# A change to a kernel

A Trainium2 kernel in raw Bass. Each change is traced through the code before it is run; then its result is given, and at the end why.

## The inputs

From the reference program:

~~~python
D_MODEL = 1024
BATCH = 1
SEQ = 512
DEPTH = 1
HEAD_DIM = 64
DSA_HEADS = 8
DIFF_HEADS = 4
DIFF_DIM = 64
IDX_HEADS = 8
IDX_DIM = 64
TOPK_MAX = 256
D_FF = 4 * D_MODEL
ROPE_THETA = 10000.0
EPS = 1e-6
Q_BLOCK = 128
NEG = -1e30
DSA_W = DSA_HEADS * HEAD_DIM
DIFF_W = DIFF_HEADS * 2 * DIFF_DIM
MIX_W = DSA_W + DIFF_W
IN_SIZES = (DSA_W, DSA_W, DSA_W,
            IDX_HEADS * IDX_DIM, IDX_DIM, IDX_HEADS,
            DIFF_W, DIFF_W, DIFF_W)
IN_COLS = int(sum(IN_SIZES))
SPLIT_POINTS = tuple(int(v) for v in np.cumsum(IN_SIZES)[:-1])
f32 = jnp.float32
N_HEADS_ATTN = 8
N_KV_HEADS = 2
HEAD_DIM_ATTN = 64
ATTN_GROUP = N_HEADS_ATTN // N_KV_HEADS
WINDOW = 128
ATTN_BLOCK = WINDOW
N_REL_BUCKETS = 32
REL_MAX_DISTANCE = 128
N_HEADS_MLSTM = 4
HEAD_DIM_MLSTM = 128
MLSTM_CHUNK = 64
CONV_WIDTH = 5
ATTN_Q_W = N_HEADS_ATTN * HEAD_DIM_ATTN
ATTN_KV_W = N_KV_HEADS * HEAD_DIM_ATTN
MLSTM_W = N_HEADS_MLSTM * HEAD_DIM_MLSTM
MLSTM_GATE_W = 2 * 2 * N_HEADS_MLSTM
def setup_inputs(seed=0):
    out = dict(first_inputs(seed))
    for name, value in second_inputs(seed + 1).items():
        if name != "x":
            out[name + "_2"] = value
    return out
def setup_inputs(seed=0):
    import zlib
    import numpy as np
    out = dict(_drawn_inputs(seed))
    spreads = {}
    factors = {'g_post_mix': 2.721,
     'g_pre_mlp': 2.857,
     'g_post_mlp': 2.903,
     'lambda_q1': 8.0,
     'norm1_g_2': 8.0,
     'attn_q_gain_2': 8.0,
     'attn_k_gain_2': 8.0,
     'attn_sink_2': 8.0,
     'rel_bias_table_2': 2.926,
     'mlstm_conv_b_2': 64.0,
     'mlstm_out_gain_2': 8.0,
     'merge_b_2': 8.0,
     'norm2_g_2': 4.714,
     'b_router_group_2': 5.27,
     'b_router_expert_2': 7.163}
    for name, (base, spread) in spreads.items():
        noise = np.random.default_rng([zlib.crc32(name.encode()), seed]).standard_normal(out[name].shape)
        drawn = base * np.exp(spread * noise) if base else spread * noise
        out[name] = __import__('jax').numpy.asarray(drawn.astype(out[name].dtype))
    for name, factor in factors.items():
        out[name] = (out[name] * factor).astype(out[name].dtype)
    return out
~~~

## The kernel

This version passes the check below. Parts that the changes do not touch are left out, as marked.

~~~python
import math
from contextlib import ExitStack
import numpy as np
import concourse.bass as bass
from concourse import mybir
F32 = mybir.dt.float32
I32 = mybir.dt.int32
ALU = mybir.AluOpType
ACT = mybir.ActivationFunctionType
AX = mybir.AxisListType
P = 128
D = 1024
SEQ = 512
NT = SEQ // P
# ... lines 15 to 27 left out
MROWS = 36
# ... lines 29 to 36 left out
QA2, KVA2, QM, KM, VM, OM, GM, MG = 0, 512, 768, 1280, 1792, 2304, 2816, 2832
def build(nc, io, out):
    ctx = ExitStack()
    with ctx:
# ... lines 41 to 44 left out
        ps = ctx.enter_context(nc.psum_tensor("ps", [P, 8, 512], F32))
        W = sb("W", [P, 6 * 4096])
        ring = [W[:, s * 4096:(s + 1) * 4096] for s in range(2)]
        R = W[:, 2 * 4096:]
# ... lines 49 to 101 left out
        qT = R[:, 11280:13328].rearrange("p (c t) -> p c t", c=4)
        kdup = R[:, 13328:14352].rearrange("p (g t) -> p g t", g=2)
        va2 = R[:, 14352:14864].rearrange("p (i c) -> p i c", i=NT)
# ... lines 105 to 113 left out
        rows = yT[0:MROWS, 0:4, :]
        one_row = yT[0:MROWS, 4, :]
        zero_row = yT[0:MROWS, 5, :]
        selr = yT[0:MROWS, 6:8, :].rearrange("p a (r m) -> p (a r) m", m=P)
# ... lines 118 to 120 left out
        colsb = gw[3].rearrange("p (q i r) -> p q i r", q=2, i=NT)
# ... lines 122 to 131 left out
        gqk = sb("gqk", [P, 2])
# ... lines 133 to 165 left out
        r_gm, r_low, r_v1, r_v2, r_dv, r_x2 = (work(NT) for _ in range(6))
        r_gd, r_ge, r_eq4, r_hg = (work(NT, NG) for _ in range(4))
        r_e, r_e2, r_eq8, r_h1, r_h2 = (work(NT, EPG) for _ in range(5))
        r_sel = work(NT, EPG, NG)
        r_rank, r_row = work(NT, NE), work(NT, NE)
        r_ov, r_cum, block_start = work(NE), work(NE), work(BLOCKS)
        more = cbuf[:, 1088:1088 + NE * (NBLK - 1)].rearrange("p (e k) -> p e k", e=NE)
        j_ex = smb[0:1, 3, 0:MAXJOBS]
        r_rows = work(2, NT)
        r_blk = work(2 * NT)
        place_hot = cbuf[:, 1280:1280 + 2 * NT * BLK].rearrange("p (n r) -> p n r", n=2 * NT)
        block_tok, from_block = (cbuf[:, a:a + 2 * NT * BLOCKS].rearrange("p (n b) -> p n b", n=2 * NT)
                                 for a in (1280 + 2 * NT * P, 1280 + 2 * NT * (P + BLOCKS)))
        j_le = smb[0:1, 2, 0:MAXJOBS * NE].rearrange("p (j e) -> p j e", e=NE)
        xs = mix[:, 0:2, :]
        ys = mix[:, 2:4, :]
        xsT = yTw[:, 0:16 * BLK].rearrange("p (s k t) -> p s k t", s=2, k=KT)
        hTa = yTw[:, 1536:1792].rearrange("p (k t) -> p k t", k=4)
        hTb = yTw[:, 1792:1920].rearrange("p (k t) -> p k t", k=4)
        sga, sgb = yTw[64:128, 1920:2432], yTw[64:128, 2432:2688]
        hida, hidb = yTw[64:128, 2688:3200], yTw[64:128, 3200:3456]
        yg = [hT[:, :, :].rearrange("p (a c) t -> p a (c t)", a=4), expert_w[0][0].rearrange("p (a c) -> p a c", a=4)]
        h_dram = nc.dram_tensor("h_scratch", (SEQ, D), F32, kind="Internal").ap()
        y_dram = nc.dram_tensor("y_scratch", (ROWS, D), F32, kind="Internal").ap()
        l_dram = nc.dram_tensor("bias_scratch", (8, P, 512), F32, kind="Internal").ap()
        w1, w2 = io["w_in"][0], io["w_in_2"][0]
        def cols_of(w, a, n):
            return w[:, a:a + n].rearrange("(k p) c -> p k c", p=P)
        chunks = [cols_of(w1, a, n) for a, n in
                  ((QI, 512), (KI, 72), (QD, 512), (KD, 512), (VD, 512), (QA, 512), (KA, 512), (VA, 512))]
        C_WO = len(chunks)
        chunks += [cols_of(io["w_out"][0], 512 * h, 512) for h in range(2)]
        C_UP = len(chunks)
# ... lines 199 to 205 stand in the diff
            return ring[c % 2][:, 0:k * n].rearrange("p (k n) -> p k n", k=k)
        def gates_view(c):
            return ring_view(c, KT, 272)[:, :, 256:272]
        def kv_view(c):
            return ring_view(c, KT, 272)[:, :, 0:256]
        const_ready = sem("const_ready")
        zero_ready = sem("zero_ready")
        x_load = [sem(f"x_load{i}") for i in range(NT)]
        small_load = sem("small_load")
        gb_load = sem("gb_load")
        gain_load, vecs_done, vecs_taken = sem("gain_load"), sem("vecs_done"), sem("vecs_taken")
        ring_load = [sem(f"ring_load{s}") for s in range(2)]
        branch_load, gates_load = sem("branch_load"), sem("gates_load")
        up_prod, up_kept, up_read, u_out = sem("up_prod"), sem("up_kept"), sem("up_read"), sem("u_out")
        w_sums, t_sums = sem("w_sums"), sem("t_sums")
        down_prod, down_kept, down_read = sem("down_prod"), sem("down_kept"), sem("down_read")
        dv = sem("dv")
        ac = sem("ac")
        sumsq_done, std_done = sem("sumsq_done"), sem("std_done")
        turn_src, turn_done, turn_evac = sem("turn_src"), sem("turn_done"), sem("turn_evac")
        proj_done = sem("proj_done")
        swap_done, rope_done = sem("swap_done"), sem("rope_done")
        val_done, wi_done, ki_dup = sem("val_done"), sem("wi_done"), sem("ki_dup")
        idx_done, relu_done, comb_done = sem("idx_done"), sem("relu_done"), sem("comb_done")
        lam_dot, lam_exp = sem("lam_dot"), sem("lam_exp")
        score_done, masked, negmax = sem("score_done"), sem("masked"), sem("negmax")
        exp_done, diff_done = sem("exp_done"), sem("diff_done")
        probT_done, pt_ready, pv_done = sem("probT_done"), sem("pt_ready"), sem("pv_done")
        o_sq, o_ss, o_std, o_evac = sem("o_sq"), sem("o_ss"), sem("o_std"), sem("o_evac")
        y_done, x_ready = sem("y_done"), sem("x_ready")
        ysumsq, ystd = sem("ysumsq"), sem("ystd")
        gates_raw, gate_abs, gate_rows = sem("gates_raw"), sem("gate_abs"), sem("gate_rows")
        conv_in, conv_done, qk_ready = sem("conv_in"), sem("conv_done"), sem("qk_ready")
        vone_done = sem("vone_done")
        vext_done, va2_done, sig_done = sem("vext_done"), sem("va2_done"), sem("sig_done")
        sq_done, ssb_done, hstd_done, qkn_done, kdup_done = (
            sem("sq_done"), sem("ssb_done"), sem("hstd_done"), sem("qkn_done"), sem("kdup_done"))
# ... lines 243 to 245 left out
        grow_done, grow_evac, scan_done, gcol_done, acol_ready, em_ready = (
            sem("grow_done"), sem("grow_evac"), sem("scan_done"), sem("gcol_done"), sem("acol_ready"),
            sem("em_ready"))
        mb_done, nmd_done, wexp_done, qk_done, sw_done, num_done, hsum_done = (
            sem("mb_done"), sem("nmd_done"), sem("wexp_done"), sem("qk_done"), sem("sw_done"),
            sem("num_done"), sem("hsum_done"))
        msq_done, mss_done, mstd_done, mnorm_done = sem("msq_done"), sem("mss_done"), sem("mstd_done"), sem("mnorm_done")
        gate_sig, u_done = sem("gate_sig"), sem("u_done")
        logits_done, r_exp, r_exp_done = sem("logits_done"), sem("r_exp"), sem("r_exp_done")
        h_store = [sem(f"h_store{s}") for s in range(2)]
        sel_ready, rank_done, slots_ready, y_zero = (
            sem("sel_ready"), sem("rank_done"), sem("slots_ready"), sem("y_zero"))
        wr_load, masks_ready = sem("wr_load"), sem("masks_ready")
        fetches = sem("fetches")
        idT_done, ids_ready, job_ready = sem("idT_done"), sem("ids_ready"), sem("job_ready")
        wg_load = [sem(f"wg_load{s}") for s in range(2)]
        wu_load = [sem(f"wu_load{s}") for s in range(2)]
        wd_load = [sem(f"wd_load{s}") for s in range(2)]
        gather = [sem(f"gather{s}") for s in range(2)]
        y_store = [sem(f"y_store{s}") for s in range(2)]
        idcol_ready = sem("idcol_ready")
        EXPERT = ("xt", "xT", "gua", "gub", "silua", "silub", "hida", "hidb", "hta", "htb", "hTa", "hTb",
                  "downa", "downb", "ysa", "ysb")
        ex = {n: sem(f"ex_{n}") for n in EXPERT}
        ov = {n: sem(f"over_{n}") for n in ("wg", "wu", "wd", "id", "gather", "store", "free")}
        y_gather = [[sem(f"y_gather{c}_{i}") for i in range(NT)] for c in range(2)]
        add_done, out_store = sem("add_done"), sem("out_store")
        G1 = [("rope", 0, c, qiT[:, c, :]) for c in range(4)]
        G1 += [("ki", 1, 0, kiT), ("rope", 2, 0, qdT[:, 0, :])]
        N_IDX_FROM = len(G1)
        G1 += [("wi", 2, 0, None)]
        G1 += [("rope", 2, c, qdT[:, c, :]) for c in range(1, 4)]
        G1 += [("rope", 3, c, kdT[:, c, :]) for c in range(4)]
        G1 += [("val", 4, i, vd[:, i, :]) for i in range(NT)]
        for chunk, dst in ((5, qaT), (6, kaT)):
            G1 += [("rope", chunk, c, dst[:, c, :]) for c in range(4)]
# ... lines 282 to 290 stand in the diff
        def bank2(g):
            n = g - len(G1)
            return 4 + n % 4 if n < BESIDE else 4 + n % 2
        IDX = [(i, h) for i in range(1, NT) for h in range(8)]
        def idx_part(g):
            n = 3 * (g - N_IDX_FROM)
            return list(enumerate(IDX))[n:n + 3] if n >= 0 else []
        IDX_END = N_IDX_FROM + len(IDX) // 3
        units = []
        for i in range(NT):
            w = (i + 1) * P
            cm = cmask[:, 512 - w:512]
            diffs, topks = [], []
            for h in range(4):
                maps = [(qdT[64 * c:64 * c + 64, h, i * P:(i + 1) * P], kdT[64 * c:64 * c + 64, h, 0:w], cm)
                        for c in range(2)]
                diffs.append(dict(maps=maps, w=w, k0=0, v=vd, vc=(h * P, (h + 1) * P), oc=(h * P, (h + 1) * P),
                                  kind="diff", tile=i, h=h, g=2 * i, dc=16 * i + 2 * h, last=h == 3, scale=HD ** -0.5))
            for h in range(8):
                r = 64 * (h % 2)
                m = cm if i == 0 else dmask[:, i - 1, 0:w]
                topks.append(dict(maps=[(qaT[r:r + 64, h // 2, i * P:(i + 1) * P], kaT[r:r + 64, h // 2, 0:w], m)],
                                  w=w, k0=0, v=va, vc=(h * HD, (h + 1) * HD), oc=(h * HD, (h + 1) * HD), g=2 * i + 1,
                                  kind="topk", tile=i, h=h, dc=16 * i + 8 + h, last=h == 7, scale=HD ** -0.5))
            for h in range(4):
                units += [diffs[h], topks[h]]
            units += topks[4:]
        N_UNITS1 = len(units)
        for n in range(NT):
            lo, hi = max(0, n - 1), min(NT, n + 2)
            for h in range(8):
                r, off = 64 * (h % 2), (lo - n + 1) * P
                w = (hi - lo) * P
                kv = h // 4
                units.append(dict(maps=[(qT[r:r + 64, h // 2, n * P:(n + 1) * P], kdup[r:r + 64, kv, lo * P:hi * P],
                                         bias[:, h, off:off + w])],
                                  w=w, k0=lo, v=va2, vc=(kv * HD, (kv + 1) * HD), oc=(h * HD, (h + 1) * HD),
                                  kind="window", tile=n, h=h, g=2 * NT + n, dc=16 * NT + 8 * n + h, last=h == 7,
                                  scale=1.0))
# ... lines 330 to 341 left out
        def beside(a):
            n, last = len(G2) - BESIDE, len(PAIRS) + 1
            return range(BESIDE + n * min(a, last) // last, BESIDE + n * min(a + 1, last) // last)
        MAPS = m
        chunk_done = {}
        for g, it_ in enumerate(G1 + G2):
            chunk_done[it_[1]] = (proj_done, g + 1)
        for half in range(2):
            chunk_done[C_WO + half] = (y_done, 4 * (half + 1))
            for br_ in range(2):
                chunk_done[C_MERGE + 3 * half + br_] = (proj_done, len(G1) + len(G2) + 8 * half + 4 * (br_ + 1))
# ... lines 353 to 373 left out
        def _(sp):
            for i in range(NT):
                sp.dma_start(x[:, i, :], io["x"][0, i * P:(i + 1) * P, :]).then_inc(x_load[i], 16)
            def load(c, src):
# ... lines 378 to 380 left out
                dst = kv_view(c) if c == C_GATES else ring_view(c, k, n)
# ... lines 382 to 404 left out
            for h in range(2):
                small_in(gqk[64 * h:64 * h + 64, 0:1], io["attn_q_gain_2"][0].rearrange("(p o) -> p o", o=1))
                small_in(gqk[64 * h:64 * h + 64, 1:2], io["attn_k_gain_2"][0].rearrange("(p o) -> p o", o=1))
# ... lines 408 to 421 left out
            for n, src in enumerate(chunks2):
                load(C_P2 + n, src)
                if C_P2 + n == C_GATES:
                    sp.dma_start(gates_view(C_GATES), cols_of(w2, GM, 16)).then_inc(gates_load, 16)
# ... lines 426 to 472 left out
        def _(pool):
# ... lines 474 to 505 left out
            then(pool.memset(yT[0:MROWS, :, :], 0.0))
# ... lines 507 to 556 left out
        def _(pe):
# ... lines 558 to 779 left out
            count = dict(conv=0, vm=0, qn=0, om=0)
            pending = []
            def norm_sums():
                q, = pending
                pending.clear()
                pe.wait_ge(sq_done, q)
                b = q % 4
                group(b, hstd_done, q)
                pe.matmul(ps[:, b, :], ones[:, :], stage[:, 0, (q % 2) * 512:(q % 2) * 512 + 512],
                          start=True, stop=True).then_inc(ssb_done, 1)
            def gate_rows_out():
                pe.wait_ge(gate_rows, 1)
                for q in range(2):
                    take(4 + q)
                    for i in range(NT):
                        ins = pe.transpose(ps[0:MROWS, 4 + q, i * P:(i + 1) * P], GL[:, q, i, :], ident[:, :])
                    ins.then_inc(grow_done, 1)
                    free_when[4 + q] = (grow_evac, q + 1)
            def gate_columns():
                pe.wait_ge(scan_done, 1)
                take(4)
                for q in range(2):
                    for i in range(NT):
                        n = q * NT + i
                        ins = pe.transpose(ps[:, 4, n * MROWS:(n + 1) * MROWS], rows[0:MROWS, q, i * P:(i + 1) * P],
                                           ident[0:MROWS, 0:MROWS])
                ins.then_inc(gcol_done, 1)
                free_when[4] = (em_ready, 1)
            def dense(n):
                kind, c, j = G2[n]
# ... lines 810 to 812 left out
                if kind in ("conv", "qnorm", "knorm", "om"):
# ... lines 814 to 816 left out
                    elif kind == "om":
                        count["om"] += 1
                        group(bank, sig_done, count["om"])
                    else:
                        count["qn"] += 1
                        group(bank, qkn_done, count["qn"])
                    wv = kv_view(c) if kind == "knorm" else ring_view(c, KT, 512)
# ... lines 824 to 846 left out
                if pending:
                    norm_sums()
                if kind in ("qnorm", "knorm"):
                    pending.append(count["qn"])
                if kind == "om" and j == 0:
                    gate_rows_out()
                if kind == "om" and j == 2:
                    gate_columns()
            for n in range(BESIDE):
                dense(n)
            pe.wait_ge(kdup_done, 2)
            pe.wait_ge(va2_done, 2)
            def bcast_m(r):
                h, dr = r // 2, r % 2
                group(4 + r % 2, wexp_done, 7 * (r + 1))
                pe.matmul(ps[:, 4 + r % 2, :], selr[:, dr * 4 + h, :], rows[0:MROWS, 3, :],
                          start=True, stop=True).then_inc(mb_done, 1)
            def qk(h):
                for j in range(NT):
                    group(j, sw_done, 4 * (2 * h + 1) + j + 1)
                    pe.matmul(ps[:, j, :], qkT[:, 4 + h, j * P:(j + 1) * P], qkT[:, h, :],
                                    start=True, stop=True).then_inc(qk_done, 1)
            def num(r):
                h, dr = r // 2, r % 2
                pe.wait_ge(sw_done, 4 * (r + 1))
                group(6, hsum_done, r + 1)
                group(7, hsum_done, r + 1)
                for i in range(NT):
                    js = range(0, i + 1) if dr == 0 else range(i, NT)
                    for j in js:
                        ins = pe.matmul(ps[:, 6 + i // 2, (i % 2) * 129:(i % 2) * 129 + 129],
                                        E[:, r % 2, j, i * P:(i + 1) * P], vext[:, j, h, :],
                                        start=(j == js[0]), stop=(j == js[-1]))
# ... lines 880 to 885 stand in the diff
                        group(m % 2, masked, m + 1)
                        pe.matmul(ps[:, m % 2, 0:un["w"]], q, k, start=True, stop=True).then_inc(score_done, 1)
                def turn_probs(p):
                    for un in PAIRS[p]:
                        u, m = un["u"], un["m"]
                        pe.wait_ge(exp_done, m + 1)
                        group(2 + u % 2, pt_ready, u + 1)
                        for k in range(un["w"] // P):
                            ins = pe.transpose(ps[:, 2 + u % 2, k * P:(k + 1) * P], smb[:, m % 4, k * P:(k + 1) * P],
                                               ident[:, :])
                        ins.then_inc(probT_done, 1)
                def values(p):
                    for un in PAIRS[p]:
                        u = un["u"]
                        pe.wait_ge(pt_ready, u + 1)
                        bank = 6 + un["g"] % 2
                        if un["h"] == 0:
                            group(bank, o_evac, un["g"] + 1)
                        n = un["w"] // P
                        for k in range(n):
                            ins = pe.matmul(ps[:, bank, un["oc"][0]:un["oc"][1]], ptb[:, u % 2, k * P:(k + 1) * P],
                                            un["v"][:, un["k0"] + k, un["vc"][0]:un["vc"][1]],
                                            start=(k == 0), stop=(k == n - 1))
                        ins.then_inc(pv_done, 1)
                for a in range(len(PAIRS) + 3):
                    if a < len(PAIRS):
                        scores(a)
                    if 0 <= a - 1 < len(PAIRS):
# ... lines 914 to 919 stand in the diff
            pe.wait_ge(qk_ready, 8)
            pe.wait_ge(acol_ready, 1)
            pe.wait_ge(em_ready, 1)
            pe.wait_ge(vext_done, 4)
            pe.wait_ge(vone_done, 1)
            bcast_m(0)
            qk(0)
            bcast_m(1)
            for r in range(8):
                if r + 2 < 8:
                    bcast_m(r + 2)
                if r % 2 and r < 7:
                    qk(r // 2 + 1)
                num(r)
            def merge_gates(half):
                for br_ in range(2):
                    c = C_MERGE + 3 * half + br_
                    use_chunk(c)
                    for j in range(4):
                        gs = 8 * half + 4 * br_ + j
                        group(4 + gs % 4, gate_sig, gs + 1)
                        for k in range(KT):
                            ins = pe.matmul(ps[:, 4 + gs % 4, :], ring_view(c, KT, 512)[:, k, j * P:(j + 1) * P],
                                            hT[:, k, :], start=(k == 0), stop=(k == KT - 1))
                        ins.then_inc(proj_done, 1)
                        if half == 0 and br_ == 1 and j < 2:
                            turn(T_BR, [2 * j, 2 * j + 1])
            bo = 0
            for half in range(2):
                merge_gates(half)
                c = C_MERGE + 3 * half + 2
                pe.wait_ge(turn_evac, 40)
                use_chunk(c)
# ... lines 953 to 1092 left out
        def _(act):
# ... lines 1094 to 1101 left out
            def norm(n, i):
# ... lines 1103 to 1108 left out
                act.activation(std[:, q:q + 1], ss[:, q:q + 1], ACT.Sqrt, bias=epsc[:, 0:1], scale=1.0 / D
                               ).then_inc(std_done, 1)
            def y_norm(e, i):
# ... lines 1112 to 1118 left out
                act.activation(stdy[:, q:q + 1], ssy[:, q:q + 1], ACT.Sqrt, bias=epsc[:, 0:1], scale=1.0 / D
# ... lines 1120 to 1131 left out
            act.activation(lamv[:, 2:4], lamv[:, 0:2], ACT.Exp).then_inc(lam_exp, 1)
# ... lines 1133 to 1159 left out
            def attention(us):
                us = list(us)
                def exps(un):
                    for c in range(len(un["maps"])):
                        m = un["m"] + c
                        act.wait_ge(negmax, m + 1)
                        if un["kind"] == "window":
                            act.activation(es[:, m - M1 + 0:m - M1 + 1], sink[:, un["h"]:un["h"] + 1], ACT.Exp,
                                           bias=nm[:, m:m + 1])
                        row = smb[:, m % 4, 0:un["w"]]
                        act.activation(row, row, ACT.Exp, bias=nm[:, m:m + 1], scale=un["scale"],
# ... lines 1171 to 1177 left out
                for a in range(len(us) + 6):
# ... lines 1179 to 1182 left out
                    for lag, part in ((4, 0), (5, 1)):
                        if 0 <= a - lag < len(us):
# ... lines 1185 to 1194 left out
                            else:
                                act.wait_ge(o_ss, i + 1)
                                act.activation(hstd[:, 4 * i:4 * i + 4], hss[:, 4 * i:4 * i + 4], ACT.Sqrt,
                                               bias=epsc[:, 0:1], scale=1.0 / P).then_inc(o_std, 1)
            attention(ALL1)
            y_norm_then(0, T_MLP)
            def keep(dst, bank, after, n, done):
                act.wait_ge(after, n)
                act.activation(dst, ps[:, bank, :], ACT.Copy).then_inc(done, 1)
            for c in range(8):
                if c:
                    act.wait_ge(up_read, 7 * (c - 1) + 2)
                keep(smb[:, 0, :], up_bank(c, "P1"), up_prod, 7 * c + 1, up_kept)
            act.wait_ge(up_read, 51)
            for half in range(2):
                if half:
                    act.wait_ge(down_read, 2)
                keep(smb[:, 0, :], DOWN_BANK["P1"], down_prod, 28 * half + 22, down_kept)
            y_norm_then(1, T_N1)
            qn = 0
            def silu(c):
                act.wait_ge(conv_done, c + 1)
                act.activation(qkT[:, c, :], qkT[:, c, :], ACT.Silu, bias=convb[:, c:c + 1]).then_inc(qk_ready, 1)
            def head_std(q):
                act.wait_ge(ssb_done, q)
                if q >= 3:
                    act.wait_ge(qkn_done, q - 2)
                act.activation(stage[:, 1, (q % 2) * 512:(q % 2) * 512 + 512], ps[:, q % 4, :], ACT.Sqrt,
                               bias=epsc[:, 0:1], scale=1.0 / HD).then_inc(hstd_done, 1)
            def dense(n):
                nonlocal qn
                kind, _, c = G2[n]
# ... lines 1227 to 1232 stand in the diff
                    act.activation(convin[:, at, 2:514], src, ACT.Copy).then_inc(conv_in, 1)
                    if at in (2, 4, 6):
                        silu(at - 2)
                        silu(at - 1)
                elif kind == "vm":
                    act.activation(vext[:, c, :, 0:DM], src.rearrange("p (h e) -> p h e", h=4), ACT.Copy
                                   ).then_inc(vext_done, 1)
                elif kind in ("qnorm", "knorm"):
                    qn += 1
# ... lines 1242 to 1248 stand in the diff
                    act.activation(va2[:, 2 * c:2 * c + 2, :], src[:, 0:288].rearrange("p (t n) -> p t n", t=2)[:, :, 0:P],
                                   ACT.Copy).then_inc(va2_done, 1)
                    if c == 1:
                        fv = G[:, :, :].rearrange("p i (d k h) -> p k i d h", d=2, k=2)[:, 1]
                        lv = [lfw[:, q, :, :].rearrange("p i (d h) -> p i d h", d=2) for q in range(3)]
                        then(act.activation(lv[0], fv, ACT.Abs))
# ... lines 1255 to 1262 stand in the diff
                    act.activation(sigT[:, c, :], src, ACT.Copy).then_inc(sig_done, 1)
# ... lines 1264 to 1274 stand in the diff
                def exps(p):
                    for un in PAIRS[p]:
                        m, w = un["m"], un["w"]
                        act.wait_ge(negmax, m + 1)
                        act.activation(es[:, m - M1:m - M1 + 1], sink[:, un["h"]:un["h"] + 1], ACT.Exp,
                                       bias=nm[:, m:m + 1])
                        row = smb[:, m % 4, 0:w]
                        act.activation(row, row, ACT.Exp, bias=nm[:, m:m + 1], scale=un["scale"],
                                       accum_out=den[:, un["dc"]:un["dc"] + 1]).then_inc(exp_done, 1)
                def take_turned(p):
                    for un in PAIRS[p]:
                        u, w = un["u"], un["w"]
                        act.wait_ge(probT_done, u + 1)
                        act.wait_ge(pv_done, u - 1)
                        act.activation(ptb[:, u % 2, 0:w], ps[:, 2 + u % 2, 0:w], ACT.Copy).then_inc(pt_ready, 1)
# ... lines 1290 to 1295 stand in the diff
                        dense(n)
            window_pairs()
            act.wait_ge(pv_done, len(units))
            act.wait_ge(acol_ready, 1)
            for r in range(8):
                h, dr = r // 2, r % 2
                act.wait_ge(nmd_done, r + 1)
                if r >= 2:
                    act.wait_ge(num_done, r - 1)
                for j in range(NT):
                    a_col = colsb[:, 0, j, 32 * dr + h:32 * dr + h + 1]
                    act.activation(E[:, r % 2, j, j * P:(j + 1) * P], nmd[:, r % 2, j, :], ACT.Exp, bias=a_col
                                   ).then_inc(wexp_done, 1)
                    lo, hi = ((j + 1) * P, 512) if dr == 0 else (0, j * P)
                    if lo < hi:
                        act.activation(E[:, r % 2, j, lo:hi], ps[:, 4 + r % 2, lo:hi], ACT.Exp, bias=a_col
                                       ).then_inc(wexp_done, 1)
            act.wait_ge(sig_done, 4)
            act.activation(sigT[:, :, :], sigT[:, :, :], ACT.Sigmoid).then_inc(sig_done, 1)
            act.wait_ge(hsum_done, 8)
            for a in range(NT + 1):
                if a < NT:
                    if a >= 2:
                        act.wait_ge(mss_done, a - 1)
                    act.activation(stage[:, a % 2, 0:512], mix[:, a, 512:1024], ACT.Square).then_inc(msq_done, 1)
                if a >= 1:
                    act.wait_ge(mss_done, a)
                    at = 16 + 4 * (a - 1)
                    act.activation(hstd[:, at:at + 4], hss[:, at:at + 4], ACT.Sqrt, bias=epsc[:, 0:1], scale=1.0 / DM
                                   ).then_inc(mstd_done, 1)
            gs = 0
            for half in range(2):
                for br_ in range(2):
                    for j in range(4):
                        bank = 4 + gs % 4
                        gs += 1
                        act.wait_ge(proj_done, len(G1) + len(G2) + gs)
# ... lines 1333 to 1344 left out
            for n in range(2):
                act.wait_ge(r_exp, n + 1)
                if n == 0:
                    act.activation(r_ge, r_gd, ACT.Exp).then_inc(r_exp_done, 1)
                else:
                    act.activation(r_x2, r_dv, ACT.Exp).then_inc(r_exp_done, 1)
# ... lines 1351 to 1385 left out
        def _(dve):
# ... lines 1387 to 1529 left out
            def attention(us):
                us = list(us)
                def scores(un):
                    w = un["w"]
                    for c, (_, _, mask) in enumerate(un["maps"]):
# ... lines 1535 to 1544 left out
                        else:
                            dve.tensor_scalar(nm[:, m:m + 1], mx[:, m:m + 1], -un["scale"], None, ALU.mult
# ... lines 1547 to 1711 left out
                    dve.wait_ge(down_kept, half + 1)
                    dve.tensor_tensor(col_[0], wide(s1), wide(ps[:, DOWN_BANK["P2"], :]), ALU.add).then_inc(down_read, 1)
                next(following, None)
                if last:
                    dve.wait_ge(down_prod, 7 * n + 4)
                    dve.tensor_tensor(acc, s1, ps[:, DOWN_BANK["P6"], :], ALU.add).then_inc(down_read, 1)
                    dve.wait_ge(down_read, read + 2)
                    dve.tensor_tensor(both, acc, ps[:, DOWN_BANK["P5"], :], ALU.add).then_inc(down_read, 1)
                next(following, None)
                if last:
                    dve.wait_ge(down_prod, 7 * n + 5)
                    dve.wait_ge(down_read, read + 3)
                    dve.tensor_tensor(col_[1], wide(both), wide(ps[:, DOWN_BANK["P3"], :]), ALU.add).then_inc(down_read, 1)
                next(following, None)
                if last:
                    dve.wait_ge(down_prod, 7 * n + 6)
                    dve.tensor_tensor(acc, acc, ps[:, DOWN_BANK["P7"], :], ALU.add).then_inc(down_read, 1)
                    dve.wait_ge(down_read, read + 5)
                    dve.tensor_tensor(col_[3], wide(acc), wide(ps[:, DOWN_BANK["P5"], :]), ALU.add).then_inc(down_read, 1)
                next(following, None)
                if last:
                    dve.wait_ge(down_prod, 7 * n + 7)
                    dve.tensor_tensor(col_[2], wide(acc), wide(ps[:, DOWN_BANK["P4"], :]), ALU.subtract).then_inc(down_read, 1)
                next(following, None)
            epilog(1, T_N1)
            dve.memset(vext[:, :, :, DM:DM + 1], 1.0).then_inc(vone_done, 1)
            for a in (0, 514):
                dve.memset(convin[:, :, a:a + 2], 0.0)
            then(dve.tensor_scalar(gqk[:, 0:1], gqk[:, 0:1], HD ** -0.5, None, ALU.mult))
            qn = 0
            def head_norm(q):
                bank = bank2([a for a, x_ in enumerate(G2) if x_[0] in ("qnorm", "knorm")][q - 1] + len(G1))
# ... lines 1744 to 1751 stand in the diff
                        r = slice(64 * h, 64 * h + 64)
                        ins = dve.scalar_tensor_tensor(out=kdup[r, h, :], in0=ps[r, bank, :], scalar=gqk[r, 1:2],
                                                       in1=rs[r, :], op0=ALU.mult, op1=ALU.mult)
                    ins.then_inc(qkn_done, 1)
            def dense(n):
                nonlocal qn
                kind, _, c = G2[n]
                g = n + len(G1)
                bank = bank2(g)
                if kind == "va2":
                    dve.wait_ge(proj_done, g + 1)
                    gbb = gateb[:, :].unsqueeze(1).broadcast_to([P, 2, 16])
# ... lines 1764 to 1770 stand in the diff
                    gv = G[:, :, :].rearrange("p i (d k h) -> p k i d h", d=2, k=2)
                    lv = [lfw[:, q, :, :].rearrange("p i (d h) -> p i d h", d=2) for q in range(3)]
                    dve.wait_ge(gate_abs, 1)
                    then(dve.tensor_scalar(lv[0], gv[:, 1], 0.0, None, ALU.min))
                    then(dve.tensor_tensor(lfw[:, 0], lfw[:, 0], lfw[:, 2], ALU.subtract))
                    for dr in range(2):
                        dve.tensor_copy(GL[:, 0, :, 32 * dr:32 * dr + 4], gv[:, 0, :, dr, :])
                        ins = dve.tensor_copy(GL[:, 1, :, 32 * dr:32 * dr + 4], lv[0][:, :, dr, :])
                    ins.then_inc(gate_rows, 1)
                elif kind == "conv":
                    at = n - BESIDE
                    dve.wait_ge(conv_in, at + 1)
                    acc = qkT[:, at, :]
                    for w in range(CONV):
                        tap = convin[:, at, w:w + 512]
                        if w == 0:
                            then(dve.tensor_scalar(acc, tap, convw[:, at, 0:1], None, ALU.mult))
                        else:
                            ins = dve.scalar_tensor_tensor(out=acc, in0=tap, scalar=convw[:, at, w:w + 1], in1=acc,
                                                           op0=ALU.mult, op1=ALU.add)
                            if w < CONV - 1:
                                then(ins)
                            else:
# ... lines 1794 to 1800 stand in the diff
                        dve.wait_ge(grow_done, q + 1)
                        dve.tensor_copy(rows[:, q, :], ps[0:MROWS, 4 + q, :]).then_inc(grow_evac, 1)
                    dve.wait_ge(grow_evac, 2)
                    order = ((slice(0, 4), slice(None)), (slice(32, 36), slice(None, None, -1)))
                    for pr, fr in order:
                        ins = dve.tensor_tensor_scan(rows[pr, 2, fr], one_row[pr, fr], rows[pr, 1, fr], 0.0, ALU.mult, ALU.add)
                    then(ins)
                    then(dve.tensor_tensor(rows[:, 0, :], rows[:, 0, :], rows[:, 2, :], ALU.subtract))
                    for pr, fr in order:
                        ins = dve.tensor_tensor_scan(rows[pr, 3, fr], zero_row[pr, fr], rows[pr, 0, fr], 0.0, ALU.add, ALU.max)
                    then(ins)
                    then(dve.tensor_tensor(rows[:, 1, :], rows[:, 2, :], rows[:, 3, :], ALU.add))
                    dve.tensor_scalar(rows[:, 3, :], rows[:, 3, :], -1.0, None, ALU.mult).then_inc(scan_done, 1)
                elif kind == "om" and c == 2:
                    dve.wait_ge(gcol_done, 1)
                    dve.tensor_copy(colsb[:, 0, :, :], ps[:, 4, 0:NT * MROWS].rearrange("p (i r) -> p i r", i=NT)
                                    ).then_inc(acol_ready, 1)
            for n in range(BESIDE):
                dense(n)
            dve.wait_ge(bias_load, 16)
            def window_pairs():
                def scores(p):
                    for un in PAIRS[p]:
                        m, w, mask = un["m"], un["w"], un["maps"][0][2]
                        dve.wait_ge(score_done, m + 1)
                        dve.wait_ge(probT_done, map_unit[m - 4] + 1)
                        dve.tensor_tensor_reduce(smb[:, m % 4, 0:w], ps[:, m % 2, 0:w], mask, 1.0, LOWEST,
                                                 ALU.add, ALU.max, mx[:, m:m + 1]).then_inc(masked, 1)
                        dve.wait_ge(masked, m + 1)
                        dve.tensor_scalar(nm[:, m:m + 1], mx[:, m:m + 1], sink[:, un["h"]:un["h"] + 1], -1.0,
                                          ALU.max, ALU.mult).then_inc(negmax, 1)
# ... lines 1832 to 1841 stand in the diff
                tri = (fmask[:, :] if r % 2 == 0 else cmask[:, 384:512])
                dve.wait_ge(mb_done, r + 1)
                if r >= 2:
                    dve.wait_ge(wexp_done, 7 * (r - 1))
                dve.tensor_tensor(nmd[:, r % 2, :, :], ps[:, 4 + r % 2, :].rearrange("p (j t) -> p j t", j=NT),
                                  tri.unsqueeze(1).broadcast_to([P, NT, P]), ALU.add).then_inc(nmd_done, 1)
            def weigh(r):
                for j in range(NT):
                    dve.wait_ge(qk_done, 4 * (r // 2) + j + 1)
                    lo, hi = (j * P, 512) if r % 2 == 0 else (0, (j + 1) * P)
                    if j == 0:
                        dve.wait_ge(wexp_done, 7 * (r + 1))
                    dve.scalar_tensor_tensor(out=E[:, r % 2, j, lo:hi], in0=ps[:, j, lo:hi], scalar=DM ** -0.5,
                                             in1=E[:, r % 2, j, lo:hi], op0=ALU.mult, op1=ALU.mult).then_inc(sw_done, 1)
            def head_sum(r):
                h, dr = r // 2, r % 2
                dve.wait_ge(num_done, r + 1)
                nd = ps[:, 6:8, 0:258].rearrange("p b (c e) -> p b c e", e=DM + 1)
                d0, d1 = mden[:, 0, :], mden[:, 1, :]
                then(dve.tensor_copy(d0.rearrange("p (b c) -> p b c", b=2), nd[:, :, :, DM]))
                then(dve.scalar_tensor_tensor(out=d1, in0=d0, scalar=-1.0, in1=d0, op0=ALU.mult, op1=ALU.max))
                then(dve.tensor_tensor(d1, d1, colsb[:, 1, :, 32 * dr + h], ALU.max))
                then(dve.reciprocal(d0, d1))
                at = slice(512 + h * DM, 512 + (h + 1) * DM)
                for b_ in range(2):
                    dst = mix[:, 2 * b_:2 * b_ + 2, at]
                    tmp = stage[:, 0, b_ * 256:(b_ + 1) * 256].rearrange("p (c e) -> p c e", c=2)
                    ins = dve.tensor_tensor(dst if dr == 0 else tmp, nd[:, b_, :, 0:DM],
                                            bc(d0[:, 2 * b_:2 * b_ + 2], DM), ALU.mult)
                    if dr == 0:
                        if b_ == 1:
                            ins.then_inc(hsum_done, 1)
                    else:
# ... lines 1875 to 2100 left out
~~~

## The check

Each version is built for the chip and then run in the instruction-level simulator with its race detector on. The run must end, and the outputs must be finite and agree with the reference within bounds. A version can fail by a data race, a semaphore race, a deadlock, NaN or inf, wrong values, a read of memory that it has not written, or a refusal by the build. The simulator fills memory that was never written with NaN and refuses most reads of bytes that still belong to an earlier tile. The race detector takes semaphore waits and drains, with what follows from them, as order. Queue order serves between TensorE's matmuls and transposes, except in the row-tile case below; on another engine it does not order a compute instruction's write after an earlier compute instruction's read, whatever the distance. It also counts as data races, when nothing orders them, two engines on one PSUM bank and 32-partition quadrant, reads included; two matmuls from different row tiles of one tiling mode into one bank and quadrant; and two Pool instructions in which different Q7 cores both read or both write the same 16 partitions, the cores being counted from each operand's start partition. A wait on an engine's compute instruction covers its earlier compute instructions. Most reads of SBUF or PSUM bytes last written under another tensor's name are refused, padding included.

## Change 1, to the kernel above

~~~diff
--- before.py
+++ after.py
@@ -199,7 +199,7 @@
         C_DOWN = C_UP + 8
         C_P2 = C_DOWN + 8
         chunks2 = [cols_of(w2, a, n) for a, n in
-                   ((VM, 512), (QA2, 512), (KVA2, 256), (QM, 512), (KM, 512), (OM, 512))]
+                   ((VM, 512), (KVA2, 256), (QA2, 512), (QM, 512), (KM, 512), (OM, 512))]
         C_MERGE = C_P2 + len(chunks2)
         C_WO2 = C_MERGE + 6
         def ring_view(c, k, n):
@@ -282,9 +282,9 @@
         G1 += [("val", 7, i, va[:, i, :]) for i in range(NT)]
         b = C_P2
         G2 = [("vm", b, i) for i in range(NT)]
-        G2 += [("qnorm", b + 1, c) for c in range(4)]
-        C_GATES = b + 2
-        G2 += [("knorm", b + 2, 0), ("va2", b + 2, 0), ("va2", b + 2, 1)]
+        C_GATES = b + 1
+        G2 += [("knorm", b + 1, 0), ("va2", b + 1, 0), ("va2", b + 1, 1)]
+        G2 += [("qnorm", b + 2, c) for c in range(4)]
         BESIDE = len(G2)
         G2 += [("conv", b + 3, c) for c in range(4)] + [("conv", b + 4, c) for c in range(4)]
         G2 += [("om", b + 5, c) for c in range(4)]
@@ -880,6 +880,8 @@
                 ins.then_inc(num_done, 1)
             def window_pairs():
                 def scores(p):
+                    if p < 4:
+                        pe.wait_ge(qkn_done, 2 + p)
                     for un in PAIRS[p]:
                         m = un["m"]
                         q, k, _ = un["maps"][0]
@@ -914,6 +916,8 @@
                         turn_probs(a - 1)
                     if 0 <= a - 2 < len(PAIRS):
                         values(a - 2)
+                    if a == 0:
+                        norm_sums()
                     for n in beside(a):
                         dense(n)
             window_pairs()
@@ -1227,6 +1231,11 @@
                 g = n + len(G1)
                 bank = bank2(g)
                 src = ps[:, bank, :]
+                if kind == "om" and c == 3:
+                    act.wait_ge(acol_ready, 1)
+                    act.activation(colsb[:, 1, :, :],
+                                   ps[:, 4, NT * MROWS:2 * NT * MROWS].rearrange("p (i r) -> p i r", i=NT),
+                                   ACT.Exp, scale=-1.0).then_inc(em_ready, 1)
                 act.wait_ge(proj_done, g + 1)
                 if kind == "conv":
                     at = n - BESIDE
@@ -1242,7 +1251,7 @@
                     if qn >= 3:
                         act.wait_ge(ssb_done, qn - 2)
                     act.activation(stage[:, 0, (qn % 2) * 512:(qn % 2) * 512 + 512], src, ACT.Square).then_inc(sq_done, 1)
-                    if qn >= 2:
+                    if qn >= 3:
                         head_std(qn - 1)
                 elif kind == "va2":
                     act.wait_ge(gates_raw, c + 1)
@@ -1255,8 +1264,8 @@
                         then(act.activation(lv[1], lv[0], ACT.Exp, scale=-1.0))
                         act.activation(lv[2], lv[1], ACT.Ln, bias=1.0).then_inc(gate_abs, 1)
                         return
-                    head_std(5)
-                    act.wait_ge(qkn_done, 5)
+                    head_std(1)
+                    act.wait_ge(qkn_done, 1)
                     act.activation(kdup[64:128, 0, :], kdup[0:64, 0, :], ACT.Copy).then_inc(kdup_done, 1)
                     act.activation(kdup[0:64, 1, :], kdup[64:128, 1, :], ACT.Copy).then_inc(kdup_done, 1)
                 else:
@@ -1264,11 +1273,6 @@
                     if c == 0:
                         silu(6)
                         silu(7)
-                    if c == 2:
-                        act.wait_ge(acol_ready, 1)
-                        act.activation(colsb[:, 1, :, :],
-                                       ps[:, 4, NT * MROWS:2 * NT * MROWS].rearrange("p (i r) -> p i r", i=NT),
-                                       ACT.Exp, scale=-1.0).then_inc(em_ready, 1)
             for n in range(BESIDE):
                 dense(n)
             def window_pairs():
@@ -1290,6 +1294,8 @@
                 for a in range(len(PAIRS) + 3):
                     if a < len(PAIRS):
                         exps(a)
+                    if a == 0:
+                        head_std(5)
                     if 0 <= a - 1 < len(PAIRS):
                         take_turned(a - 1)
                     for n in beside(a):
@@ -1744,8 +1750,8 @@
                 dve.wait_ge(hstd_done, q)
                 rs = stage[:, 1, (q % 2) * 512:(q % 2) * 512 + 512]
                 then(dve.reciprocal(rs, rs))
-                if q <= 4:
-                    dve.scalar_tensor_tensor(out=qT[:, q - 1, :], in0=ps[:, bank, :], scalar=gqk[:, 0:1], in1=rs,
+                if q > 1:
+                    dve.scalar_tensor_tensor(out=qT[:, q - 2, :], in0=ps[:, bank, :], scalar=gqk[:, 0:1], in1=rs,
                                              op0=ALU.mult, op1=ALU.mult).then_inc(qkn_done, 1)
                 else:
                     for h in range(2):
@@ -1764,7 +1770,7 @@
                     dve.tensor_tensor(G[:, 2 * c:2 * c + 2, :], ps[:, bank, 0:288].rearrange("p (t n) -> p t n", t=2)[:, :, P:144],
                                       gbb, ALU.add).then_inc(gates_raw, 1)
                     if c == 0:
-                        head_norm(5)
+                        head_norm(1)
                         return
                     dve.wait_ge(gates_raw, 2)
                     dve.wait_ge(const_ready, 2)
@@ -1794,7 +1800,7 @@
                                 ins.then_inc(conv_done, 1)
                 elif kind in ("qnorm", "knorm"):
                     qn += 1
-                    if qn >= 2:
+                    if qn >= 3:
                         head_norm(qn - 1)
                 elif kind == "om" and c == 0:
                     for q in range(2):
@@ -1832,10 +1838,13 @@
                 for a in range(len(PAIRS) + 3):
                     if a < len(PAIRS):
                         scores(a)
+                    if a == 0:
+                        head_norm(5)
                     if a >= 3 and PAIRS[a - 3][1]["last"]:
                         outputs(PAIRS[a - 3][1])
-                    for n in beside(a):
-                        dense(n)
+                    if a:
+                        for n in beside(a - 1):
+                            dense(n)
             window_pairs()
             dve.wait_ge(em_ready, 1)
             def masked_m(r):
~~~

### Trace

1. Hunks in order.
- `chunks2`: KVA2 becomes chunk b+1, QA2 b+2; touches ring slots.
- G2: vm n=0-3, knorm 4, va2 5-6, qnorm 7-10; `C_GATES = b + 1`; BESIDE stays 11.
- PE `scores`: waits `qkn_done` at 2+p for p<4.
- PE window loop: `norm_sums()` at a=0, bank q%4, `ssb_done`.
- ACT `dense`: the `em_ready` activation on bank 4 moves from after om c=2 to before the `proj_done` wait of om c=3.
- ACT norms: `head_std(qn-1)` from qn 3; va2 c=0 takes `head_std(1)` and `qkn_done` 1; `head_std(5)` moves to window a=0.
- DVE: q=1 writes `kdup`, q>1 writes `qT[:, q-2]`; `head_norm(1)` in va2 c=0, `head_norm(5)` at window a=0; the beside work runs one trip later.

2. Ring. Does the 256-wide chunk still get its view? `dst = kv_view(c) if c == C_GATES` and the gates DMA test `C_P2 + n == C_GATES` both follow b+1. `wv = kv_view(c) if kind == "knorm"` uses the same c. `chunk_done[it_[1]]` is recomputed from the list: b+1 ends at the second va2 (n=6), b+2 at n=10. The slot owners follow. The body of `load` is left out, but the printed keys agree.

3. PE norm queue. Does `q, = pending` always find one entry? n=4 appends 1. n=5 runs sums 1. n=6 finds none. n=7 appends 2; n=8 runs 2 and appends 3; n=9 runs 3 and appends 4; n=10 runs 4 and appends 5. Window a=0 runs 5 before any `dense`. One entry each time.

4. ACT and DVE norm counts. ACT: Square 1 at knorm; `head_std(1)` at va2 c=0; Square 2 without a std; qn 3, 4, 5 run std 2, 3, 4; window a=0 runs std 5. `hstd_done` therefore rises in q order. DVE: `head_norm(1)` at va2 c=0; qn 3, 4, 5 run 2, 3, 4; a=0 runs 5. In `head_norm` the index list is [4,7,8,9,10], giving banks 4,7,4,5,6, which match `bank2`. Destinations for q=2..5 are qT 0..3, and `gqk[:, 0:1]` is still the q gain.

5. Stage slots. Square q uses slot q%2. For q=5, `act.wait_ge(ssb_done, 3)` precedes the overwrite of slot 1. For std 5, `act.wait_ge(qkn_done, 3)` precedes. Square 2 and std 2 use slot 0, new in this run of the norms. Square 3 waits `ssb_done` 1, and std 3 waits `qkn_done` 1. Ordered.

6. va2 cycle? DVE at va2 c=0 increments `gates_raw` and then waits `hstd_done` 1. ACT waits `gates_raw` 1, copies va2, and runs std 1, which needs `ssb_done` 1 from PE at the end of its n=5 trip. That sum needs only `sq_done` 1. ACT then waits `qkn_done` 1, which DVE gives. At va2 c=1 DVE waits `gate_abs`, which ACT gives after `gates_raw` 2. No cycle. `kdup` halves are written by DVE at q=1 before the two ACT copies, and PE waits `kdup_done` 2.

7. PSUM banks in BESIDE. PE n=8 takes bank 4 after knorm's `qkn_done` 1. n=9 and n=10 take banks 5 and 6 behind va2; the branch of `dense` that frees va2 banks is left out. In ACT, the va2 copy follows `gates_raw`, so `va2_done` covers both readers. Conv n=11 in bank 5 follows qnorm q=4; n=12 in bank 4 follows q=3.

8. Window start. Previously `kdup_done` implied every norm was finished; which q tiles are now unfinished? qT 3 is written only by `head_norm(5)`. The pair list is left out; with `u["h"]` 0..7 and `PAIRS[p][1]["last"]`, consecutive units make pair p use heads 2(p%4) and 2(p%4)+1, that is qT p%4. p=0 waits `qkn_done` 2 (qT 0), p=1 waits 3, p=2 waits 4, p=3 waits 5 (qT 3). Later pairs are covered by that last wait.

9. Sum 5 against the scores. It goes to bank 1. `scores(0)` uses banks 0 and 1 (64 maps come before, so m=64, 65). `group(1, hstd_done, 5)` first meets bank 1's earlier owner, `masked` 66, so the DVE read is finished. `scores(1)` into bank 1 then meets `hstd_done` 5. Cycle? DVE scores(0) needs PE scores(0) only. ACT exps(0) needs `negmax`, then std 5 needs `ssb_done` 5. PE sum 5 needs `masked` 66. DVE `head_norm(5)` needs `hstd_done` 5. Every wait points to an earlier item.

10. Bank 6 holds q=5 until `head_norm(5)`. The first window `values` is at a=2 with g=8, bank 6, through `group(6, o_evac, 9)`, which meets `qkn_done` 5. ACT's Square of that bank comes before `sq_done` 5, hence before the DVE read through sum and std. No bank collision.

11. DVE lag. 12 items over `last` = 17: PE and ACT run conv0..7 at a=1,2,4,5,7,8,9,11 and om0..3 at 12,14,15,16. DVE runs them one later, ending at a=17; the loop reaches 18, so none is dropped. ACT at a=4 needs `conv_done` 2: DVE conv1, a=3. At a=7 it needs 4: DVE a=6. At a=9 it needs 6: DVE conv5 at a=9, after scores(9), which needs PE scores(9), and `conv_in` 6 from ACT a=8. DVE asks nothing of ACT's a=9. At a=12 it needs 8: DVE conv7 at a=12, with `conv_in` 8 from ACT a=11. Closed.

12. Gate rows. PE a=12: om0 is in bank 5, and taking bank 5 waits `sig_done` 1 from ACT a=12, issued before the silu waits. DVE evacuates at a=13. PE om1 (a=14, bank 4) waits `grow_evac` 1; om2 (a=15, bank 5) waits 2. `gate_columns` needs `scan_done` (DVE a=13) and bank 4 free by `sig_done` 2 (ACT a=14). DVE copies at a=16 and raises `acol_ready`.

13. The moved exponential. PE om3 (a=16) takes bank 4 only after `em_ready`. Would ACT wait for om3's projection first? No: `act.wait_ge(acol_ready, 1)` and the activation stand before `act.wait_ge(proj_done, g + 1)`. DVE a=16 has no scores and needs only `gcol_done`. DVE and ACT read bank 4 one after the other through `acol_ready`. The activation reads fp32 PSUM and writes SBUF, which the Trainium skill's PSUM page permits.

14. Could the DVE lag expose an alias? ACT writes `sigT` at a=12 while DVE conv7 may still read `convin[:, 7]`; earlier, `exps(12)` implied that conv was over. The allocations of `sigT`, `convin` and `stage` are left out, so an overlap is neither shown nor excluded. Likewise the window's `outputs` on DVE (first at a=6) has left-out lines, but it is on the engine that finished `head_norm(5)` at a=0.

15. Weighing. Counters, banks and the lagged schedule all close, and no fault is found on the printed lines. The riskiest new access is the read of late qT 3 by `scores(3)`, closed by `pe.wait_ge(qkn_done, 2 + p)`; next is sum 5 in bank 1, closed by `group(b, hstd_done, q)`. The remaining risk is an unseen alias. The forecast is a pass.

Verdict before the run: it passes the check (chance of passing: 84 in 100).

### Result

The version passed the check. It also gave the right result on a Trainium2 chip.

## Why change 1 passed

A near version deadlocked:

~~~text
DeadlockException: Deadlock detected!
simulate(): machine quiescent with 11 timeline(s) still parked — deadlock:
  Core 0: DVE waits for ACT, ACT waits for PE, PE waits for DVE.
  The program has branches, so an instruction said to be still to come may never run.
  Core 0: DVE is stuck at I-7441 (Reciprocal, kernel.py:1751): hstd_done (Sem170) is 4 and must be >= 5. ACT I-5306 (Activation, kernel.py:1226) would add 1, but comes 1 instruction after I-5305, where ACT is stuck.
  Core 0: ACT is stuck at I-5305 (EventSemaphore, just before kernel.py:1226): ssb_done (Sem169) is 4 and must be >= 5. PE I-2835 (Matmult, kernel.py:788) would add 1, but PE is stuck at it.
[cut]
~~~

From that version to this one:

~~~diff
--- before.py
+++ after.py
@@ -1232,4 +1232,9 @@
                 bank = bank2(g)
                 src = ps[:, bank, :]
+                if kind == "om" and c == 3:
+                    act.wait_ge(acol_ready, 1)
+                    act.activation(colsb[:, 1, :, :],
+                                   ps[:, 4, NT * MROWS:2 * NT * MROWS].rearrange("p (i r) -> p i r", i=NT),
+                                   ACT.Exp, scale=-1.0).then_inc(em_ready, 1)
                 act.wait_ge(proj_done, g + 1)
                 if kind == "conv":
@@ -1269,9 +1274,4 @@
                         silu(6)
                         silu(7)
-                    if c == 3:
-                        act.wait_ge(acol_ready, 1)
-                        act.activation(colsb[:, 1, :, :],
-                                       ps[:, 4, NT * MROWS:2 * NT * MROWS].rearrange("p (i r) -> p i r", i=NT),
-                                       ACT.Exp, scale=-1.0).then_inc(em_ready, 1)
             for n in range(BESIDE):
                 dense(n)
@@ -1292,8 +1292,9 @@
                         act.wait_ge(pv_done, u - 1)
                         act.activation(ptb[:, u % 2, 0:w], ps[:, 2 + u % 2, 0:w], ACT.Copy).then_inc(pt_ready, 1)
-                head_std(5)
                 for a in range(len(PAIRS) + 3):
                     if a < len(PAIRS):
                         exps(a)
+                    if a == 0:
+                        head_std(5)
                     if 0 <= a - 1 < len(PAIRS):
                         take_turned(a - 1)
@@ -1835,8 +1836,9 @@
                         dve.tensor_scalar(nm[:, m:m + 1], mx[:, m:m + 1], sink[:, un["h"]:un["h"] + 1], -1.0,
                                           ALU.max, ALU.mult).then_inc(negmax, 1)
-                head_norm(5)
                 for a in range(len(PAIRS) + 3):
                     if a < len(PAIRS):
                         scores(a)
+                    if a == 0:
+                        head_norm(5)
                     if a >= 3 and PAIRS[a - 3][1]["last"]:
                         outputs(PAIRS[a - 3][1])
~~~

The tightest place is the fifth norm sum. PE issues it after `scores(0)`, into bank 1, because `b = q % 4`. By then bank 1 belongs to map 65, so `group(m % 2, masked, m + 1)` makes the sum wait for `masked` 66. DVE gives that inside its own `scores(0)`.

In this version DVE runs `scores(0)` first and `head_norm(5)` under `if a == 0:` after it. PE is then released, `ssb_done` reaches 5, `head_std(5)` gives `hstd_done` 5, and DVE proceeds.

The near version put both calls before their loops. DVE stopped at I-7441 with `hstd_done` at 4, ACT at I-5305 with `ssb_done` at 4, and PE at its sum, I-2835. The message does not name PE's semaphore; it is likely `masked`, whose increment stood behind DVE's stopped instruction.

By the code, moving DVE's call breaks this cycle by itself. With only ACT's call early, DVE could still finish `scores(0)` (not run).

The diff's first two hunks remove a second cycle, which the near version did not reach. There ACT waited for om3's `proj_done` before the exponential that gives `em_ready`, while PE's om3 needs bank 4, which `free_when[4] = (em_ready, 1)` holds until that exponential (by the code, not run).

The rule comes from the code: an engine must not wait for a result whose producer needs a later instruction of that same engine. The late norm is also guarded for its reader: `pe.wait_ge(qkn_done, 2 + p)` asks for 5 before pair 3 reads `qT` 3.

The trace in hindsight. Step 9 decided it. It found that sum 5 waits for `masked` 66 and that DVE's `scores(0)` needs only PE's `scores(0)`, which is the cycle the near version closed. Step 13 rightly cleared the other repaired place, the exponential ahead of om3's `proj_done` wait. Recounting agrees: 64 earlier maps, norm banks 4, 7, 4, 5, 6, and twelve beside items over 17, with DVE's last at a=17. 

Step 2 rested on the left-out body of `load`, step 7 on left-out lines of PE's `dense`, and step 8 on the left-out pair list. Step 5's first use of stage slot 0 rested on unseen earlier users. Step 14 left open an alias of `sigT` and `convin`, and the left-out part of `outputs`; the pass with the race detector on settles both for the simulator.

To carry over. When a norm is carried past the start of a software-pipelined loop, find the earlier owner of its PSUM bank. Check that every engine waiting for the norm has first issued the loop work that frees that bank.
